# Expert gate/up bias matmuls: one K=64 product per PSUM bank, with a wider one-hot operand built from a new selection table

A Trainium2 kernel in raw Bass, reviewed for correctness before it was run.

## The reference

~~~python
import math
import jax, jax.numpy as jnp
from jax import lax
import numpy as np
D_MODEL = 1024
BATCH = 1
SEQ = 256
DEPTH = 1
CHUNK = 64
RNN_WIDTH = 1024
RNN_BLOCKS = 16
RNN_BLOCK_DIM = RNN_WIDTH // RNN_BLOCKS
CONV_WIDTH = 4
LRU_C = 8.0
FOX_HEADS = 16
FOX_HEAD_DIM = 64
FOX_WIDTH = FOX_HEADS * FOX_HEAD_DIM
QUERY_BLOCK = 128
N_BRANCHES = 2
IN_COLS = 2 * RNN_WIDTH + 3 * FOX_WIDTH + FOX_HEADS + N_BRANCHES * D_MODEL
N_EXPERTS = 32
TOP_K = 4
D_FF = 1024
SWIGLU_LIMIT = 7.0
SWIGLU_ALPHA = 1.702
RMS_EPS = 1e-6
kernel_name = "hybrid_rglru_fox_moe_block"
def rmsnorm(x, g):
    xf = x.astype(jnp.float32)
    y = xf * lax.rsqrt(jnp.mean(xf * xf, axis=-1, keepdims=True) + RMS_EPS)
    return (y * g.astype(jnp.float32)).astype(x.dtype)
def causal_depthwise_conv(x, w, b):
    c = x.shape[-1]
    y = lax.conv_general_dilated(
        x, w[:, None, :].astype(x.dtype), window_strides=(1,),
        padding=[(CONV_WIDTH - 1, 0)],
        dimension_numbers=("NWC", "WIO", "NWC"), feature_group_count=c)
    return y + b.astype(x.dtype)
def _lin_combine(left, right):
    a_l, b_l = left
    a_r, b_r = right
    return a_l * a_r, a_r * b_l + b_r
def rg_lru(xc, w_rg, b_rg, w_ig, b_ig, lru_lambda):
    bsz, s, r = xc.shape
    xb = xc.reshape(bsz, s, RNN_BLOCKS, RNN_BLOCK_DIM)
    gate_r = jnp.einsum('bshi,hij->bshj', xb, w_rg).reshape(bsz, s, r) + b_rg
    gate_i = jnp.einsum('bshi,hij->bshj', xb, w_ig).reshape(bsz, s, r) + b_ig
    rt = jax.nn.sigmoid(gate_r.astype(jnp.float32))
    it = jax.nn.sigmoid(gate_i.astype(jnp.float32))
    log_a = -LRU_C * rt * jax.nn.softplus(-lru_lambda.astype(jnp.float32))
    a = jnp.exp(log_a)
    mult = jnp.sqrt(-jnp.expm1(2.0 * log_a))
    bterm = mult * (it * xc.astype(jnp.float32))
    nc = s // CHUNK
    a_c = a.reshape(bsz, nc, CHUNK, r).transpose(1, 0, 2, 3)
    b_c = bterm.reshape(bsz, nc, CHUNK, r).transpose(1, 0, 2, 3)
    def step(h0, ab):
        ac, bc = ab
        acum, bcum = lax.associative_scan(_lin_combine, (ac, bc), axis=1)
        h = acum * h0[:, None, :] + bcum
        return h[:, -1, :], h
    h0 = jnp.zeros((bsz, r), jnp.float32)
    _, hs = lax.scan(step, h0, (a_c, b_c))
    return hs.transpose(1, 0, 2, 3).reshape(bsz, s, r)
def forgetting_attention(q, k, v, cum_logf):
    s = q.shape[2]
    scale = 1.0 / math.sqrt(FOX_HEAD_DIM)
    outs = []
    for i in range(s // QUERY_BLOCK):
        q0 = i * QUERY_BLOCK
        q1 = q0 + QUERY_BLOCK
        logits = jnp.einsum('bhqd,bhkd->bhqk', q[:, :, q0:q1].astype(jnp.float32),
                            k[:, :, :q1].astype(jnp.float32)) * scale
        logits = logits + (cum_logf[:, :, q0:q1, None] - cum_logf[:, :, None, :q1])
        qpos = jnp.arange(q0, q1)[:, None]
        kpos = jnp.arange(q1)[None, :]
        logits = jnp.where(kpos <= qpos, logits, -jnp.inf)
        p = jax.nn.softmax(logits, axis=-1).astype(v.dtype)
        outs.append(jnp.einsum('bhqk,bhkd->bhqd', p, v[:, :, :q1]))
    return jnp.concatenate(outs, axis=2)
def moe_ffn(h, w_router, b_router, w_gate_up, b_gate_up, w_down, b_down):
    bsz, s, d = h.shape
    t = h.reshape(bsz * s, d)
    logits = (t @ w_router).astype(jnp.float32) + b_router.astype(jnp.float32)
    top_v, top_i = lax.top_k(logits, TOP_K)
    top_w = jax.nn.softmax(top_v, axis=-1)
    combine = jnp.sum(jax.nn.one_hot(top_i, N_EXPERTS, dtype=jnp.float32) * top_w[..., None], axis=1)
    combine = combine.astype(h.dtype)
    out = jnp.zeros_like(t)
    for e in range(N_EXPERTS):
        gu = t @ w_gate_up[e] + b_gate_up[e]
        gate = jnp.minimum(gu[:, :D_FF], SWIGLU_LIMIT)
        up = jnp.clip(gu[:, D_FF:], -SWIGLU_LIMIT, SWIGLU_LIMIT)
        glu = gate * jax.nn.sigmoid(SWIGLU_ALPHA * gate)
        y = ((up + 1.0) * glu) @ w_down[e] + b_down[e]
        out = out + combine[:, e:e + 1] * y
    return out.reshape(bsz, s, d)
def setup_inputs(seed: int = 0) -> dict:
    key = jax.random.key(seed)
    ks = jax.random.split(key, 24)
    f32 = jnp.float32
    nrm = lambda k, shape, scale: jax.random.normal(k, shape, f32) * scale
    u = jax.random.uniform(ks[9], (RNN_WIDTH,), f32, 0.9, 0.999)
    sig_l = u ** (1.0 / LRU_C)
    lru_lambda = jnp.log(sig_l) - jnp.log1p(-sig_l)
    return {
        "x": nrm(ks[0], (BATCH, SEQ, D_MODEL), 1.0),
        "g_mix": 1.0 + nrm(ks[1], (D_MODEL,), 0.02),
        "w_in": nrm(ks[2], (D_MODEL, IN_COLS), D_MODEL ** -0.5),
        "conv_w": nrm(ks[3], (CONV_WIDTH, RNN_WIDTH), CONV_WIDTH ** -0.5),
        "conv_b": nrm(ks[4], (RNN_WIDTH,), 0.01),
        "w_rg": nrm(ks[5], (RNN_BLOCKS, RNN_BLOCK_DIM, RNN_BLOCK_DIM), RNN_BLOCK_DIM ** -0.5),
        "b_rg": nrm(ks[6], (RNN_WIDTH,), 0.01),
        "w_ig": nrm(ks[7], (RNN_BLOCKS, RNN_BLOCK_DIM, RNN_BLOCK_DIM), RNN_BLOCK_DIM ** -0.5),
        "b_ig": nrm(ks[8], (RNN_WIDTH,), 0.01),
        "lru_lambda": lru_lambda,
        "b_f": 2.0 + nrm(ks[10], (FOX_HEADS,), 0.1),
        "w_lru_out": nrm(ks[11], (RNN_WIDTH, D_MODEL), RNN_WIDTH ** -0.5),
        "w_fox_out": nrm(ks[12], (FOX_WIDTH, D_MODEL), FOX_WIDTH ** -0.5),
        "w_o": nrm(ks[13], (D_MODEL, D_MODEL), D_MODEL ** -0.5),
        "g_ffn": 1.0 + nrm(ks[14], (D_MODEL,), 0.02),
        "w_router": nrm(ks[15], (D_MODEL, N_EXPERTS), D_MODEL ** -0.5),
        "b_router": nrm(ks[16], (N_EXPERTS,), 0.01),
        "w_gate_up": nrm(ks[17], (N_EXPERTS, D_MODEL, 2 * D_FF), D_MODEL ** -0.5),
        "b_gate_up": nrm(ks[18], (N_EXPERTS, 2 * D_FF), 0.01),
        "w_down": nrm(ks[19], (N_EXPERTS, D_FF, D_MODEL), D_FF ** -0.5),
        "b_down": nrm(ks[20], (N_EXPERTS, D_MODEL), 0.01),
        "g_final": 1.0 + nrm(ks[21], (D_MODEL,), 0.02),
    }
def reference(x, g_mix, w_in, conv_w, conv_b, w_rg, b_rg, w_ig, b_ig, lru_lambda, b_f,
              w_lru_out, w_fox_out, w_o, g_ffn, w_router, b_router, w_gate_up, b_gate_up,
              w_down, b_down, g_final):
    bsz, s, _ = x.shape
    for _layer in range(DEPTH):
        h = rmsnorm(x, g_mix)
        proj = h @ w_in
        o = 0
        lru_x = proj[..., o:o + RNN_WIDTH]; o += RNN_WIDTH
        lru_gate = proj[..., o:o + RNN_WIDTH]; o += RNN_WIDTH
        q = proj[..., o:o + FOX_WIDTH]; o += FOX_WIDTH
        k = proj[..., o:o + FOX_WIDTH]; o += FOX_WIDTH
        v = proj[..., o:o + FOX_WIDTH]; o += FOX_WIDTH
        f_logit = proj[..., o:o + FOX_HEADS]; o += FOX_HEADS
        gate_lru = proj[..., o:o + D_MODEL]; o += D_MODEL
        gate_fox = proj[..., o:o + D_MODEL]
        xc = causal_depthwise_conv(lru_x, conv_w, conv_b)
        hr = rg_lru(xc, w_rg, b_rg, w_ig, b_ig, lru_lambda)
        y_lru = (hr * jax.nn.gelu(lru_gate.astype(jnp.float32), approximate=True)).astype(x.dtype)
        to_heads = lambda z: z.reshape(bsz, s, FOX_HEADS, FOX_HEAD_DIM).transpose(0, 2, 1, 3)
        logf = jax.nn.log_sigmoid(f_logit.astype(jnp.float32) + b_f.astype(jnp.float32))
        cum_logf = jnp.cumsum(logf, axis=1).transpose(0, 2, 1)
        attn = forgetting_attention(to_heads(q), to_heads(k), to_heads(v), cum_logf)
        y_fox = attn.transpose(0, 2, 1, 3).reshape(bsz, s, FOX_WIDTH)
        merged = (jax.nn.sigmoid(gate_lru) * (y_lru @ w_lru_out)
                  + jax.nn.sigmoid(gate_fox) * (y_fox @ w_fox_out))
        x = x + merged @ w_o
        x = x + moe_ffn(rmsnorm(x, g_ffn), w_router, b_router, w_gate_up, b_gate_up, w_down, b_down)
    return rmsnorm(x, g_final)
_drawn_inputs = setup_inputs
def setup_inputs(seed=0):
    import zlib
    import numpy as np
    out = dict(_drawn_inputs(seed))
    spreads = {}
    factors = {'b_rg': 26.616, 'b_ig': 25.74, 'b_gate_up': 8.0, 'b_down': 8.0, 'g_final': 20.972}
    for name, (base, spread) in spreads.items():
        noise = np.random.default_rng([zlib.crc32(name.encode()), seed]).standard_normal(out[name].shape)
        drawn = base * np.exp(spread * noise) if base else spread * noise
        out[name] = __import__('jax').numpy.asarray(drawn.astype(out[name].dtype))
    for name, factor in factors.items():
        out[name] = (out[name] * factor).astype(out[name].dtype)
    return out
~~~

## The kernel before

This version passed the check below.

Parts that the change does not touch are left out, as marked.

~~~python
import math
from contextlib import ExitStack
import numpy as np
import concourse.bass as bass
from concourse import mybir
F32 = mybir.dt.float32
F32R = mybir.dt.float32r
I32 = mybir.dt.int32
ALU = mybir.AluOpType
ACT = mybir.ActivationFunctionType
AX = mybir.AxisListType
P = 128
S, D = 256, 1024
TT = S // P
KT = D // P
HEADS, HD = 16, 64
N_EXP, TOP_K, FF = 32, 4, 1024
CONV = 4
RMS_EPS = 1e-6
LRU_C = 8.0
LIMIT, ALPHA = 7.0, 1.702
MASKED = -1e30
BIG = 3.0e38
CC = 256
CHUNK = 2048
MIX_RING = 5
SLOTS = 64
ROUNDS = S // SLOTS
PAIRS = N_EXP // 2
GU_CHUNKS, DN_CHUNKS = KT, KT // 2
EXP_CHUNKS = GU_CHUNKS + DN_CHUNKS
ALL_CHUNKS = N_EXP * EXP_CHUNKS
C_LRU, C_K, C_Q, C_V, C_LG, C_GL, C_GF, C_WL, C_WF, C_WO = (4 * i for i in range(10))
MIX_CHUNKS = 40
W_IN_COL = {C_LRU: 0, C_K: 3072, C_Q: 2048, C_V: 4096, C_LG: 1024, C_GL: 5136, C_GF: 6160}
F_COL = 5120
# ... lines 37 to 39 left out
ORDER = together(0) + [(e, c) for e in range(2, N_EXP - 2) for c in range(EXP_CHUNKS)] + together(N_EXP - 2)
PLACE = {ec: q for q, ec in enumerate(ORDER)}
SCRATCH = 1024
N_PLACES = 24
PAIR_AT = [0, 2, 4, 6, 8, 10, 20, 22, 12, 14, 16, 18]
SINGLES = 12
QUAD_AT = [0, 4, 8, 20, 12]
FIRST = [p + i for p in PAIR_AT for i in range(2)]
COMB_AT = 16
QUAD_FROM, QUAD_TO = EXP_CHUNKS * 8, EXP_CHUNKS * (N_EXP - 4)
# ... lines 50 to 62 left out
LOADS = plan()
BY_HALVES = range(N_PLACES - 4, N_PLACES)
FIRST_AGAIN = range(N_PLACES, N_PLACES + 4)
AFTER, COUNT, LOAD_OF, PLACE_OF, TOTAL = [], [], {}, {}, [0] * N_PLACES
# ... lines 67 to 74 left out
EARLY = {12: 0, 14: 1, 16: 2, 18: 3, 20: 4, 22: 5, 24: 6, 29: 7, 33: 8, 36: 9, 37: 10, 38: 11}
IDLE_PLACES = range(16, 20)
LAST_USE = max(h for h, p in PLACE_OF.items() if p in IDLE_PLACES)
BDN_LOAD = next(i for i, (h, _, _) in enumerate(LOADS) if h >= 12 * EXP_CHUNKS)
NVEC = 72
V_GMIX, V_CONVW, V_CONVB, V_BRG, V_BIG, V_LAM, V_GFFN = 0, 8, 40, 48, 56, 64, 72
def hybrid_block(nc, x, g_mix, w_in, conv_w, conv_b, w_rg, b_rg, w_ig, b_ig, lru_lambda, b_f,
# ... lines 82 to 84 left out
    with ctx:
        def sb(name, shape, dt=F32):
            return ctx.enter_context(nc.sbuf_tensor(name, shape, dt))
        def bank(name):
            return ctx.enter_context(nc.psum_tensor(name, [P, 512], F32))
        def sem(name):
            return ctx.enter_context(nc.semaphore(name))
        def alias(name, shape, dt, at):
            return nc.alloc_sbuf_tensor_at(name, shape, dt, offset=at)
        BUF = 4 * CHUNK
        PADDED = 4 * KT * (S + CONV - 1)
        slab_bytes = 26 * BUF + PADDED
        sb("slab", [P, slab_bytes // 4])
        where = [nc.sbuf_base - slab_bytes]
        def take(n=BUF):
# ... lines 100 to 102 left out
        def room(name, n):
            sb(name, [P, n // 4])
            return nc.sbuf_base - n
        in_order = ["spare", "spare2", "spare3", "spare4", "spare5", "spare6", "spare7", "lg", "k", "v", "q", "att", "xc", "mix2",
# ... lines 107 to 120 left out
        XC = alias("XC", [P, KT, S], F32, xc_at)
        r_at, i_at = at["r"], at["i"]
        R = alias("R", [P, KT, S], F32, r_at)
        I = alias("I", [P, KT, S], F32, i_at)
        y_hi = alias("y_hi", [P, KT, S], F32R, r_at)
        y_lo = alias("y_lo", [P, KT, S], F32R, i_at)
        LG = alias("LG", [P, KT, S], F32, lg_at)
        Q = alias("Q", [P, KT, S], F32, q_at)
        K = alias("K", [P, KT, S], F32, k_at)
        V = alias("V", [P, TT, D], F32, v_at)
        gl_at = take()
        GL = alias("GL", [P, KT, S], F32, gl_at)
        GF = alias("GF", [P, KT, S], F32, lp_at)
        probs_at = at["att"]
        L = alias("L", [P, 2, 3 * P], F32, probs_at)
        PT = alias("PT", [P, 2, 3 * P], F32, probs_at + 4 * 2 * 3 * P)
        bias_at = room("bias", 4 * 512)
        bias = [alias(f"bias{i}", [P, 3 * P], F32, b) for i, b in enumerate((bias_at, probs_at + 2 * 4 * 2 * 3 * P))]
        decay_rows = nc.dram_tensor("decay_rows", [HEADS, 3 * P], F32, kind="Internal").ap()
        ident = sb("ident", [P, P])
        pick = sb("pick", [P, N_EXP + 2])
        rows = alias("rows", [NVEC, P], F32, bias_at + 4 * 3 * P)
        vec = sb("vec", [P, NVEC + KT])
        wr_at = room("wr_room", 4 * KT * N_EXP)
        wr = alias("wr", [P, KT, N_EXP], F32, wr_at)
        iota = sb("iota", [P, 2, SLOTS])
        stat = sb("stat", [P, 96])
        lam = sb("lam", [P, 5, KT])
        bf = sb("bf", [HEADS, 1])
        brt = sb("brt", [P, N_EXP])
        epsc = sb("epsc", [P, 1])
        flag = sb("flag", [1, 4])
        flag_i = sb("flag_i", [1, 1], I32)
        def flat(t):
            return t[:, :, :].rearrange("p a b -> p (a b)")
        gate_w = flat(GL)[:, 0:1024].rearrange("p (j o) -> p j o", j=KT)
        wf = flat(V)[:, 0:KT * 2 * HEADS].rearrange("p (k n) -> p k n", k=KT)
        f_parts = LG[:, 2, :]
        fz = flat(LG)[0:HEADS, 0:2048].rearrange("p (n s) -> p n s", n=8)
        cumf = fz[:, 7, :]
# ... lines 161 to 181 left out
        def h2T_at(k):
            return x_sb[:, k % 2, k // 2 * S:(k // 2 + 1) * S] if k < KT - 2 else h2T_tail[:, k % 2, :]
        bgu = alias("bgu", [P, 512], F32, bias_at)
        bdn = slot[IDLE_PLACES[2]][0:N_EXP, 0:D]
        combT = slot[IDLE_PLACES[2]][0:N_EXP, D:D + S]
        gfin_b = slot[IDLE_PLACES[0]][:, 0:D]
        junk = [slot[IDLE_PLACES[0]][:, D:2 * D], yo[:, 1, :]]
        gate = flat(x_sb)[:, 0:512]
        selW = flat(x_sb)[:, 512:1024].rearrange("p (t i n) -> p t i n", t=TT, i=2)
        up = flat(x_sb)[:, 1024:1536]
        actT = gate.rearrange("p (j h s) -> p j h s", h=2, s=SLOTS)
        actT_late = flat(x_sb)[:, 512:1024].rearrange("p (j h s) -> p j h s", h=2, s=SLOTS)
        Y = flat(x_sb)[:, 1536:2048]
        actT_first = Y.rearrange("p (j h s) -> p j h s", h=2, s=SLOTS)
        Y_last = flat(GL)[:, 0:512]
        hg = flat(GL)[:, 0:1024].rearrange("p (k i s) -> p k i s", k=KT, i=2)
        selWT = flat(GL)[:, 1024:1536].rearrange("p (i n) -> p i n", i=2)
        sel = flat(GL)[:, 1536:1792].rearrange("p (t i s) -> p t i s", t=TT, i=2)
        onehot = alias("onehot", [P, 2, SLOTS], F32, wr_at)
        EW = N_EXP + TOP_K
        lg, rep, top8, msk, expw = (sb(n, [P, TT, w]) for n, w in (("lg", EW), ("rep", EW), ("top8", 8), ("msk", N_EXP), ("expw", N_EXP)))
        tri, ones = (alias(n, [P, P], F32, at)[:, :] for n, at in (("tri", gl_at + 4 * 1024), ("ones", gl_at + 4 * (1024 + P))))
        comb = flat(GL)[:, 1920:1920 + TT * N_EXP].rearrange("p (t e) -> p t e", t=TT)
        pos = flat(GL)[:, 1792:1792 + TT * N_EXP].rearrange("p (t e) -> p t e", t=TT)
        sq = [flat(GL)[:, 0:CC], flat(GL)[:, CC:2 * CC]]
        g2 = alias("g2", [2, 4 * P], F32, lg_at)
        gain = vec[:, V_GFFN:V_GFFN + KT].rearrange("p (i m) -> p m i", i=4)
        nothing = stat[:, 68:69]
        pj = [bank("pj0"), bank("pj1")]
        acc_pair = [ctx.enter_context(nc.psum_tensor(n, [P, 1024], F32)) for n in ("s", "pt")]
        ps, (pt, po) = ([both[:, 0:512], both[:, 512:1024]] for both in acc_pair)
        ga, gb = bank("ga"), bank("gb")
        ob = [po, ga]
        gate_banks = [ps, [ga, gb]]
        v_banks = [[pj[0], po], [pj[1], gb]]
        xT_bank = [ps[0], ps[1], pt, po]
        acc = [[ps[0], ps[1]], [pt, po]]
        sig_first, sig = ps[0], pj[0]
        quarter_bank = [ga, gb, ps[0], ps[1]]
        pos_at = [bank[:, 256:256 + N_EXP] for bank in (ga, pj[1])]
        mix_loaded = [sem(f"mix{i}_loaded") for i in range(MIX_RING)]
        loaded = [sem(f"slot{i}_loaded") for i in range(N_PLACES)]
        x_loaded = [sem(f"x{t}_loaded") for t in range(TT)]
        rows_loaded, gatew_loaded, small_loaded, late_loaded = (
            sem(n) for n in ("rows_loaded", "gatew_loaded", "small_loaded", "late_loaded"))
        ident_ready, pick_ready, preset, prefix_ready = (
            sem(n) for n in ("ident_ready", "pick_ready", "preset", "prefix_ready"))
        decay_stored, bias_masked = sem("decay_stored"), sem("bias_masked")
        bias_loaded = [sem(f"bias{i}_loaded") for i in range(2)]
# ... lines 231 to 255 left out
        sel_first, gathered_early, first_by_act, first_by_dve = sem("sel_first"), sem("gathered_early"), sem("first_by_act"), sem("first_by_dve")
        sel_ready, selw_ready, onehot_ready, gathered, hga_ready, hgb_ready, gate_ready, up_ready, sig_ready, glu_ready, act_ready = (
            sem(n) for n in ("sel_ready", "selw_ready", "onehot_ready", "gathered", "hga_ready", "hgb_ready", "gate_ready",
                             "up_ready", "sig_ready", "glu_ready", "act_ready"))
        selw_transposed, selwt_ready, act_transposed, actT_ready, y_ready, scattered = (
# ... lines 261 to 283 left out
        def _(sp):
# ... lines 285 to 305 left out
            def load_expert(load):
# ... lines 307 to 315 left out
                else:
                    sp.dma_start(to[:, :].rearrange("p (m x) -> p m x", m=2),
                                 w_down[bass.ds(e, 1), :, :].rearrange("e (m p i) n -> p (e m) (i n)", m=2, p=P)).then_inc(loaded[p], 16)
            def load_bias(head):
                if head >= 2:
                    sp.wait_ge(logits_ready, head - 1)
                sp.dma_start(bias[head % 2][:, :], decay_rows[head:head + 1, :].broadcast_to([P, 3 * P])).then_inc(bias_loaded[head % 2], 16)
            for c in range(MIX_CHUNKS):
                if c == 4:
# ... lines 325 to 327 left out
                    sp.dma_start(wr[:, :, :].rearrange("p (m i) n -> p m (i n)", i=4),
                                 w_router.rearrange("(m p i) n -> p m (i n)", p=P, i=4)).then_inc(small_loaded, 16)
                    sp.dma_start(brt[:, :], b_router.rearrange("(a n) -> a n", a=1).broadcast_to([P, N_EXP])).then_inc(small_loaded, 16)
                if c in EARLY:
                    load_expert(EARLY[c])
# ... lines 333 to 358 left out
            for q in range(4):
                sp.dma_start(bgu[q * N_EXP:(q + 1) * N_EXP, :], b_gate_up[:, q * 512:(q + 1) * 512]).then_inc(late_loaded, 16)
            for load in range(len(EARLY) + 1, BY_HALVES[0]):
                load_expert(load)
# ... lines 363 to 384 left out
            for part, landed in enumerate((loaded[p], end_loaded)):
                cols = slice(part * CHUNK // 2, (part + 1) * CHUNK // 2)
                sp.dma_start(slot[p][:, cols], load_src(*ORDER[h], 1)[:, cols]).then_inc(landed, 16)
            sp.dma_start(gfin_b, g_final.rearrange("(a n) -> a n", a=1).broadcast_to([P, D])).then_inc(norm_loaded, 16)
            sp.wait_ge(flag_ready, 1)
            over = sp.value_load(flag_i[0:1, 0:1], min_val=0, max_val=1)
# ... lines 391 to 404 left out
        def _(g):
# ... lines 406 to 414 left out
            for r0 in range(0, P, N_EXP):
# ... lines 416 to 419 left out
                else:
                    ins.then_inc(pick_ready, 1)
            g.iota(iota[:, :, :], pattern=[[0, 2], [1, SLOTS]], base=1, channel_multiplier=0,
                   allow_small_or_imprecise_dtypes=True).then_inc(pick_ready, 1)
            g.wait_ge(first_hi_rear, 1)
            g.tensor_tensor(w_lo[0][:, KT // 2:, :], mix[0][:, CHUNK // 2:].rearrange("p (k n) -> p k n", k=KT // 2),
# ... lines 426 to 439 left out
        def _(act):
# ... lines 441 to 600 left out
            for c in range(4):
# ... lines 602 to 608 left out
                    if c:
                        act.wait_ge(sumsq2, TT * (c - 1) + t + 1)
                    act.activation(sq[t].rearrange("p (i n) -> p i n", i=4), strips(c)[:, t, :, :], ACT.Square,
                                   accum_out=stat[:, 48 + 4 * t + c:49 + 4 * t + c]).then_inc(sumsq2, 1)
                    if c == 3:
                        act.wait_ge(h2T_psum, 3 + 2 * t)
                        act.activation(x_sb[:, :, 2 * CC + t * P:2 * CC + (t + 1) * P],
                                       acc[1][0][:, :].rearrange("p (a b) -> p a b", a=2)[:, :, t * P:(t + 1) * P],
                                       ACT.Identity).then_inc(h2T_ready, 1)
                        act.wait_ge(sumsq2_ready, t + 1)
                        act.activation(stat[:, 22 + t:23 + t], stat[:, 20 + t:21 + t], ACT.Sqrt, scale=1.0 / D,
                                       bias=epsc[:, 0:1]).then_inc(rms2, 1)
                if c == 2:
                    for half in range(2):
                        act.wait_ge(h2T_psum, half + 1)
                        act.activation(x_sb[:, :, half * CC:(half + 1) * CC], acc[0][half][:, :].rearrange("p (a b) -> p a b", a=2),
                                       ACT.Identity).then_inc(h2T_ready, 1)
                    act.activation(nothing, epsc[:, 0:1], ACT.Sqrt).then_inc(table_sets, 1)
            act.wait_ge(pick_ready, 1)
            act.wait_ge(router_psum, TT)
            act.activation(onehot[:, :, :], pick[:, 0:2].unsqueeze(2).broadcast_to([P, 2, SLOTS]), ACT.Identity).then_inc(onehot_ready, 1)
            act.wait_ge(table_sets, 1)
            act.activation(nothing, epsc[:, 0:1], ACT.Exp).then_inc(table_sets, 1)
            for t in range(TT):
                act.wait_ge(neg_top, t + 1)
                act.activation(expw[:, t, :], lg[:, t, TOP_K:], ACT.Exp, bias=stat[:, 30 + t:31 + t]).then_inc(exp_top, 1)
            act.wait_ge(vec_ready, 2)
            def hg_copy(p):
                act.wait_ge(gathered, p * 2 + 1)
                for k in range(KT // 2):
                    ins = act.activation(hg[:, k, :, :], ga[:, k * P:(k + 1) * P].rearrange("p (i s) -> p i s", i=2), ACT.Identity,
                                         scale=gain[:, k // 4, k % 4:k % 4 + 1])
                ins.then_inc(hga_ready, 1)
            def sigmoid_of(n, to=sig):
                act.wait_ge(gate_ready, n + 1)
                act.activation(to[:, :], gate, ACT.Sigmoid, scale=ALPHA).then_inc(sig_ready, 1)
            def actT_copy(n, to=actT, src=pj[0]):
                act.wait_ge(act_transposed, n + 1)
                act.activation(to, src[:, :].rearrange("p (j h s) -> p j h s", h=2, s=SLOTS), ACT.Identity).then_inc(actT_ready, 1)
            def selWT_copy(p, src=pj[1]):
                act.wait_ge(selw_transposed, p + 1)
                act.activation(selWT, src[:, :].rearrange("p (i n) -> p i n", i=2), ACT.Identity).then_inc(selwt_ready, 1)
# ... lines 651 to 672 left out
            for n in range(2, N_EXP - 1):
# ... lines 674 to 680 left out
                if n % 2 == 0:
                    if n:
                        act.wait_ge(scattered, TT * n)
                    selWT_copy(n // 2, ga if n == N_EXP - 2 else pj[1])
                if n < N_EXP - 2:
                    Y_copy(n)
                if n == COMB_AT:
                    act.wait_ge(combT_psum, 1)
                    act.activation(combT, pj[0][0:N_EXP, 0:S], ACT.Identity).then_inc(combT_ready, 1)
            sigmoid_of(N_EXP - 1)
            actT_copy(N_EXP - 1)
# ... lines 692 to 729 left out
        def _(dve):
# ... lines 731 to 755 left out
            def split_lower(c):
# ... lines 757 to 759 left out
                for half, ready in ((slice(0, KT // 2), lo_front_ready), (slice(KT // 2, KT), lo_back_ready)):
                    if c == 1:
                        dve.wait_ge(hi_ready if half.start else second_hi_front, 1)
                    if c == 0:
                        dve.wait_ge(first_hi, 1)
# ... lines 765 to 836 left out
            wr_rows = wr[:, :, :].rearrange("p (m i) n -> p m i n", i=4)
            v.tensor_tensor(wr_rows, wr_rows, gain.unsqueeze(3).broadcast_to([P, 2, 4, N_EXP]), ALU.mult).then_inc(wr_ready, 1)
            split_lower(10)
            half_log1p_end(fz[:, 3, :], fz[:, 4, :], fz[:, 5, :])
# ... lines 841 to 918 left out
            for c in range(3):
                dve.wait_ge(branch_gates, 3)
                dve.wait_ge(chunk_done, C_WF + c + 1)
                v.tensor_tensor(tmp, pj[c % 2][:, :].rearrange("p (a s) -> p a s", a=2),
                                GF[:, 2 * c:2 * c + 2, :], ALU.mult).then_inc(dve_evac, 1)
                dve.wait_ge(dve_evac, 4 + c + 1)
                v.tensor_tensor(mg[:, 2 * c:2 * c + 2, :], mg[:, 2 * c:2 * c + 2, :], tmp, ALU.add).then_inc(merged_ready, 1)
                dve.wait_ge(merged_ready, c + 1)
                split_lower(C_WF + c + 2)
                dve.wait_ge(m_hi_ready, c + 1)
                v.tensor_tensor(y_lo[:, 2 * c:2 * c + 2, :], mg[:, 2 * c:2 * c + 2, :],
                                y_hi[:, 2 * c:2 * c + 2, :].bitcast(F32), ALU.subtract).then_inc(m_lo_ready, 1)
            for j in (KT - 2, KT - 1):
                if j == KT - 2:
                    dve.wait_ge(half_chunk, 1)
                    link(v.tensor_tensor(tmp[:, 0, :], pj[1][:, 0:S], GF[:, j, :], ALU.mult))
                else:
                    dve.wait_ge(chunk_done, C_WF + 4)
                    v.tensor_tensor(tmp[:, 1, :], gb[:, 0:S], GF[:, j, :], ALU.mult).then_inc(dve_evac, 1)
                    dve.wait_ge(dve_evac, 8)
                v.tensor_tensor(mg[:, j, :], mg[:, j, :], tmp[:, j % 2, :], ALU.add).then_inc(merged_ready, 1)
                dve.wait_ge(merged_ready, j - 2)
                dve.wait_ge(m_hi_ready, j - 2)
                v.tensor_tensor(y_lo[:, j, :], mg[:, j, :], y_hi[:, j, :].bitcast(F32), ALU.subtract).then_inc(m_lo_ready, 1)
            def build_onehot(p):
                v.tensor_copy(onehot[:, :, :], pick[:, bass.ds(p * 2, 2)].unsqueeze(2).broadcast_to([P, 2, SLOTS])).then_inc(onehot_ready, 1)
            split_lower(C_WO + 1)
            link(v.memset(lg[:, :, 0:TOP_K], BIG))
            for c in range(3):
                dve.wait_ge(chunk_done, C_WO + c + 1)
                v.tensor_tensor(strips(c).rearrange("q t i n -> q t n i"),
                                x_sb[:, :, c * CC:(c + 1) * CC].rearrange("q t (n i) -> q t n i", i=4),
                                pj[c % 2][:, :].rearrange("q (t n i) -> q t n i", t=TT, i=4), ALU.add).then_inc(dve_evac, 1)
                if C_WO + c + 2 < MIX_CHUNKS:
                    split_lower(C_WO + c + 2)
            def add_last(t):
                v.tensor_tensor(strips(3)[:, t, :, :].rearrange("q i n -> q n i"),
                                x_sb[:, t, 3 * CC:].rearrange("q (n i) -> q n i", i=4),
                                pj[1 - t][:, t * CC:(t + 1) * CC].rearrange("q (n i) -> q n i", i=4), ALU.add).then_inc(x2_last, 1)
            def copy_h2T(t):
                dve.wait_ge(h2T_psum, 4 + 2 * t)
                cols = slice(t * P, (t + 1) * P)
                v.tensor_copy(h2T_tail[:, :, cols], acc[1][1][:, :].rearrange("p (a b) -> p a b", a=2)[:, :, cols]).then_inc(h2T_last, 1)
            def sum_squares(t):
# ... lines 963 to 992 left out
            def combine_weights():
# ... lines 994 to 996 left out
                link(v.reciprocal(stat[:, 34:36], stat[:, 32:34]))
                v.tensor_tensor(comb, expw[:, :, :], stat[:, 34:36].unsqueeze(2).broadcast_to([P, TT, N_EXP]), ALU.mult).then_inc(comb_ready, 1)
                dve.wait_ge(comb_ready, 1)
            def find_overflow():
                dve.wait_ge(maxT_psum, 1)
                link(v.reduce_max(flag[0:1, 0:1], po[0:1, 0:P], AX.X))
                link(v.tensor_scalar(flag[0:1, 1:2], flag[0:1, 0:1], float(SLOTS) + 0.5, None, ALU.is_gt))
                v.tensor_copy(flag_i[0:1, 0:1], flag[0:1, 1:2]).then_inc(flag_ready, 1)
            def select(p, t):
# ... lines 1006 to 1020 left out
            def build_sel_at(p, marks):
                v.tensor_tensor(sel, iota[:, :, :].unsqueeze(1).broadcast_to([P, TT, 2, SLOTS]),
                                pos[:, :, bass.ds(p * 2, 2)].unsqueeze(3).broadcast_to([P, TT, 2, SLOTS]),
                                ALU.is_equal).then_inc(marked, 1)
                dve.wait_ge(marked, marks + 1)
                v.tensor_tensor(sel.rearrange("p t i s -> p t (i s)"), sel.rearrange("p t i s -> p t (i s)"),
                                stat[:, 26:28].unsqueeze(2).broadcast_to([P, TT, P]), ALU.mult).then_inc(sel_ready, 1)
            def weigh_sel_at(p, marks):
                wide = [P, 2, 2, SLOTS]
                halves = [selW[:, t, :, :].rearrange("p i (u s) -> p i u s", u=2) for t in range(TT)]
                for t in range(TT):
                    v.tensor_tensor(halves[t], iota[:, :, :].unsqueeze(1).broadcast_to(wide),
                                    pos[:, t, bass.ds(p * 2, 2)].unsqueeze(2).unsqueeze(3).broadcast_to(wide),
                                    ALU.is_equal).then_inc(marked, 1)
                dve.wait_ge(marked, marks + 3)
                for t in range(TT):
                    ins = v.tensor_tensor(halves[t], halves[t],
                                          comb[:, t, bass.ds(p * 2, 2)].unsqueeze(2).unsqueeze(3).broadcast_to(wide), ALU.mult)
                ins.then_inc(selw_ready, 1)
            def hg_copy(p):
                dve.wait_ge(gathered, p * 2 + 2)
                v.tensor_tensor(hg[:, KT // 2:, :, :].rearrange("p i e s -> p i (e s)"),
                                gb[:, :].rearrange("p (i n) -> p i n", i=4),
                                gain[:, 1, :].unsqueeze(2).broadcast_to([P, KT // 2, P]), ALU.mult).then_inc(hgb_ready, 1)
            def glu_of(n, chunks=None, sig=sig):
                dve.wait_ge(chunk_done, n * EXP_CHUNKS + (MIX_CHUNKS + GU_CHUNKS) if chunks is None else chunks)
                v.tensor_scalar(gate, pj[0][:, :], LIMIT, None, ALU.min).then_inc(gate_ready, 1)
                v.tensor_scalar(up, pj[1][:, :], LIMIT, -LIMIT, ALU.min, ALU.max).then_inc(up_ready, 1)
                dve.wait_ge(gate_ready, n + 1)
                dve.wait_ge(sig_ready, n + 1)
                v.tensor_tensor(gate, gate, sig[:, :], ALU.mult).then_inc(glu_ready, 1)
                dve.wait_ge(up_ready, n + 1)
                dve.wait_ge(glu_ready, n + 1)
                v.scalar_tensor_tensor(up, up, 1.0, gate, ALU.add, ALU.mult).then_inc(act_ready, 1)
            dve.wait_ge(pick_ready, 2)
            positions(0)
            select(0, 0).then_inc(sel_first, 1)
            rms_inverse(1)
            logits(1)
            mask(1)
            negate_top(0)
            negate_top(1)
            positions(1)
            select(0, 1).then_inc(sel_ready, 1)
            combine_weights()
            v.tensor_reduce(stat[:, 36:37], pos[:, :, :], AX.XY, ALU.max).then_inc(maxp_ready, 1)
            def first_copy(j, ready):
                v.tensor_tensor(hg[:, 2 * j:2 * j + 2, :, :].rearrange("p k i s -> p k (i s)"),
                                quarter_bank[j][:, 0:2 * P].rearrange("p (k n) -> p k n", k=2),
                                gain[:, j // 2, j % 2 * 2:j % 2 * 2 + 2].unsqueeze(2).broadcast_to([P, 2, P]), ALU.mult).then_inc(ready, 1)
            dve.wait_ge(gathered_early, 2)
            first_copy(1, first_by_dve)
            weigh_sel(0)
# ... lines 1074 to 1095 left out
            with dve.If(over > 0):
                with dve.Fori(1, ROUNDS) as r:
                    dve.wait_ge(scattered, r * (TT * N_EXP))
                    v.tensor_scalar(pos[:, :, 0:N_EXP], pos[:, :, 0:N_EXP], -float(SLOTS), None,
                                    ALU.add).then_inc(moe_round, 1)
                    with dve.Fori(0, PAIRS) as p:
# ... lines 1102 to 1115 left out
            def final(t, h):
                cols = slice(h * 512, (h + 1) * 512)
                v.scalar_tensor_tensor(yo[:, t, cols], acc[t][h][:, :], stat[:, 44 + t:45 + t], gfin_b[:, cols],
                                       ALU.mult, ALU.mult).then_inc(final_ready, 1)
            def mean_of_half(t, half):
                return v.tensor_scalar(stat[:, 72 + t:73 + t], half, 1.0 / D, RMS_EPS, ALU.mult, ALU.add)
            dve.wait_ge(norm_loaded, 32)
# ... lines 1123 to 1137 left out
        def _(pe):
            mm = nc.tensor.matmul
            pe.wait_ge(ident_ready, 1)
            def stay_awake(count, to=pj[1]):
                for _ in range(count):
                    mm(to[:, 0:P], ident[:, :], ident[:, :], start=True, stop=True)
# ... lines 1144 to 1214 left out
            def first_chunk():
                front, rear = range(0, KT // 2), range(KT // 2, KT)
                def product(w, x_, k, first=False, end=False):
                    for a in range(2):
                        last = mm((pj[0], gb)[a][:, 0:S], w[0][:, k, a * P:(a + 1) * P], x_[:, k, :], start=first, stop=end)
# ... lines 1220 to 1260 left out
            def sum_f_parts():
                pe.wait_ge(f_parts_ready, 1)
                pe.wait_ge(pick_ready, 1)
                mm(po[0:2 * HEADS, 0:S], pick[:, 0:2 * HEADS], f_parts, start=True, stop=True).then_inc(f_psum, 1)
            for c in range(KT):
                chunk(C_K + c)
# ... lines 1267 to 1344 left out
            def last_chunk():
# ... lines 1346 to 1348 left out
                for t in range(TT):
                    for k in range(KT):
# ... lines 1351 to 1364 left out
                        for n, (w, x_) in enumerate(((w_hi[b], y_hi), (w_hi[b], y_lo), (w_lo[r], y_hi))):
                            last = mm(pj[b - t][:, t * CC:(t + 1) * CC], x_[:, k, t * P:(t + 1) * P], w[:, k, :],
                                      start=(k == 0 and n == 0), stop=(k == KT - 1 and n == 2))
                        if k == (KT - 1, KT // 2 - 1)[t]:
# ... lines 1369 to 1385 left out
            pe.wait_ge(mask_ready, 1)
            mm(pos_at[0], tri, msk[:, 0, :], start=True, stop=True).then_inc(pos_psum, 1)
            mm(pos_at[1], ones, msk[:, 0, :], start=True, stop=False)
            pe.wait_ge(h2T_ready, 4)
            route(2, 1)
            pe.wait_ge(h2T_last, 2)
            route(3, 1).then_inc(router_psum, 1)
            def transpose_max():
                pe.wait_ge(maxp_ready, 1)
                nc.tensor.transpose(po[0:1, 0:P], stat[:, 36:37], ident[:, :]).then_inc(maxT_psum, 1)
            def add_residual(t, h):
                mm(acc[t][h][:, :], ident[:, :], as_read(x2)[:, t, h, :, :].rearrange("q i n -> q n i"), start=False, stop=True,
                   skip_group_check=True)
            def gather_half(b):
                for k in range(b * KT // 2, (b + 1) * KT // 2):
                    for t in range(TT):
                        last = mm((ga, gb)[b][:, k % 4 * P:(k % 4 + 1) * P], x2[:, t, k * P:(k + 1) * P], sel[:, t, :, :],
                                  start=(t == 0), stop=(t == TT - 1))
                last.then_inc(gathered, 1)
            def gate_up_bias(i, start=True):
                for q in range(4):
                    h, r = SLOTS * (q % 2), slice(q * N_EXP, (q + 1) * N_EXP)
                    mm(pj[q // 2][h:h + SLOTS, :], onehot[r, i, :], bgu[r, :], start=start, stop=False, skip_group_check=not start,
                       tile_position=(q * N_EXP, h))
            def gate_up(i, chunk_at, pair=None, between=None):
                if pair != 0:
                    gate_up_bias(i)
                for c in range(GU_CHUNKS):
                    w = chunk_at(c)
                    if between:
                        between(c)
                    if pair == 0 and c == 3:
                        gather_tile(2, 1)
                        gather_tile(3, 1)
                    if pair == 0 and c % 4 < 2:
                        pe.wait_ge(first_by_act, c // 2 + c % 2 + 1)
                    elif pair == 0 and c % 2 == 0:
                        pe.wait_ge(first_by_dve, c // 4 + 1)
                    if pair == 0 and c == 2:
                        pe.wait_ge(late_loaded, 64)
                        pe.wait_ge(onehot_ready, 1)
                        gate_up_bias(0, start=False)
                    if c == KT // 2 and pair:
                        pe.wait_ge(hgb_ready, pair)
                    for q in range(4):
                        h = SLOTS * (q % 2)
                        last = mm(pj[q // 2][h:h + SLOTS, :], hg[:, c, i, :], w[:, q * 512:(q + 1) * 512],
                                  start=(pair == 0 and c == 0), stop=(c == GU_CHUNKS - 1), skip_group_check=(pair == 0))
                        if pair == 0 and c < len(FIRST_AGAIN) and q == 1:
                            last.then_inc(gates_read, 1)
                    last.then_inc(chunk_done, 1)
            def transpose_selW(to=pj[1]):
                for i in range(2):
                    for t in range(TT):
                        last = nc.tensor.transpose(to[:, (i * TT + t) * P:(i * TT + t + 1) * P], selW[:, t, i, :], ident[:, :])
                last.then_inc(selw_transposed, 1)
            def transpose_act(to=pj[0]):
                for j in range(4):
                    last = nc.tensor.transpose(to[:, j * P:(j + 1) * P],
                                               up.rearrange("p (r i) -> p i r", i=4)[:, j, :], ident[:, :])
                last.then_inc(act_transposed, 1)
            def transpose_comb():
                for t in range(TT):
                    last = nc.tensor.transpose(pj[0][0:N_EXP, t * P:(t + 1) * P], comb[:, t, :], ident[:, :])
                last.then_inc(combT_psum, 1)
            def add_down_bias(t):
                for h in range(2):
                    mm(acc[t][h][:, :], combT[:, t * P:(t + 1) * P], bdn[:, h * 512:(h + 1) * 512], start=False, stop=True,
                       skip_group_check=True)
            def down(i, chunk_at, actT=actT, to=gb, which=range(DN_CHUNKS), second_half=None):
                for c in which:
                    w = chunk_at(GU_CHUNKS + c)
                    for a in range(2):
# ... lines 1459 to 1461 left out
                        for q in range(2):
                            h = SLOTS * q
                            last = mm(to[h:h + SLOTS, :], actT[:, f % 4, f // 4, :],
                                      w[:, a * D + q * 512:a * D + (q + 1) * 512], start=(f == 0), stop=(f == KT - 1))
                    last.then_inc(chunk_done, 1)
            def scatter(i, t, first=False, Y=Y, signal=None):
                for q in range(2):
                    h = SLOTS * q
                    last = mm(acc[t][q][:, :], selWT[h:h + SLOTS, i, t * P:(t + 1) * P], Y[h:h + SLOTS, :],
                              start=first, stop=True, skip_group_check=True)
                    if signal and q == 0:
# ... lines 1473 to 1483 left out
            pe.wait_ge(mask_ready, 2)
            mm(pos_at[1], tri, msk[:, 1, :], start=False, stop=True).then_inc(pos_psum, 1)
            gather_tile(1, 0)
            gather_tile(3, 0)
# ... lines 1488 to 1524 left out
            for n in range(2, N_EXP - 1):
# ... lines 1526 to 1528 left out
                if i == 0:
                    pe.wait_ge(hga_ready, p)
                    pe.wait_ge(onehot_ready, p + 1)
                else:
                    pe.wait_ge(selwt_ready, p + 1)
# ... lines 1534 to 1582 left out
            with pe.If(over > 0):
                with pe.Fori(1, ROUNDS) as r:
                    with pe.Fori(0, PAIRS) as p:
# ... lines 1586 to 1590 left out
                        pe.wait_ge(hgb_ready, pair)
                        pe.wait_ge(onehot_ready, pair + 1)
                        for i in range(2):
                            n = r * N_EXP + p * 2 + i
# ... lines 1595 to 1610 left out
_INS = ["x", "g_mix", "w_in", "conv_w", "conv_b", "w_rg", "b_rg", "w_ig", "b_ig", "lru_lambda", "b_f", "w_lru_out",
        "w_fox_out", "w_o", "g_ffn", "w_router", "b_router", "w_gate_up", "b_gate_up", "w_down", "b_down", "g_final"]
def kernel(**inputs):
# ... lines 1614 to 1617 left out
    for name in _INS:
        a = np.ascontiguousarray(inputs[name])
        arrays[f"in_{name}"] = a
        args.append(nc.dram_tensor(f"in_{name}", a.shape, mybir.dt.from_np(a.dtype), kind="ExternalInput").ap())
    out = nc.dram_tensor("out_0", inputs["x"].shape, F32, kind="ExternalOutput").ap()
# ... lines 1623 to 1626 left out
~~~

## The change

The gate/up bias of each expert was added by four K=32 matmuls, one for each 64-partition half of `pj[0]` and `pj[1]`. The change replaces them with two K=64 matmuls that each cover a whole bank. For this, `onehot` gains a column group for each half, [P, 4, SLOTS], expanded from a table `half_pick` that selects both the expert row and the half. The `pick_ready` thresholds rise by one on ScalarE and VectorE so that both wait for the table. PE then issues half as many bias matmuls for each expert.

~~~diff
--- before.py
+++ after.py
@@ -138,8 +138,9 @@
         bias = [alias(f"bias{i}", [P, 3 * P], F32, b) for i, b in enumerate((bias_at, probs_at + 2 * 4 * 2 * 3 * P))]
         decay_rows = nc.dram_tensor("decay_rows", [HEADS, 3 * P], F32, kind="Internal").ap()
         ident = sb("ident", [P, P])
         pick = sb("pick", [P, N_EXP + 2])
+        half_pick = sb("half_pick", [P, N_EXP, 2])
         rows = alias("rows", [NVEC, P], F32, bias_at + 4 * 3 * P)
         vec = sb("vec", [P, NVEC + KT])
         wr_at = room("wr_room", 4 * KT * N_EXP)
         wr = alias("wr", [P, KT, N_EXP], F32, wr_at)
@@ -196,9 +197,9 @@
         Y_last = flat(GL)[:, 0:512]
         hg = flat(GL)[:, 0:1024].rearrange("p (k i s) -> p k i s", k=KT, i=2)
         selWT = flat(GL)[:, 1024:1536].rearrange("p (i n) -> p i n", i=2)
         sel = flat(GL)[:, 1536:1792].rearrange("p (t i s) -> p t i s", t=TT, i=2)
-        onehot = alias("onehot", [P, 2, SLOTS], F32, wr_at)
+        onehot = alias("onehot", [P, 4, SLOTS], F32, wr_at)
         EW = N_EXP + TOP_K
         lg, rep, top8, msk, expw = (sb(n, [P, TT, w]) for n, w in (("lg", EW), ("rep", EW), ("top8", 8), ("msk", N_EXP), ("expw", N_EXP)))
         tri, ones = (alias(n, [P, P], F32, at)[:, :] for n, at in (("tri", gl_at + 4 * 1024), ("ones", gl_at + 4 * (1024 + P))))
         comb = flat(GL)[:, 1920:1920 + TT * N_EXP].rearrange("p (t e) -> p t e", t=TT)
@@ -623,11 +624,12 @@
                         act.wait_ge(h2T_psum, half + 1)
                         act.activation(x_sb[:, :, half * CC:(half + 1) * CC], acc[0][half][:, :].rearrange("p (a b) -> p a b", a=2),
                                        ACT.Identity).then_inc(h2T_ready, 1)
                     act.activation(nothing, epsc[:, 0:1], ACT.Sqrt).then_inc(table_sets, 1)
-            act.wait_ge(pick_ready, 1)
+            act.wait_ge(pick_ready, 2)
             act.wait_ge(router_psum, TT)
-            act.activation(onehot[:, :, :], pick[:, 0:2].unsqueeze(2).broadcast_to([P, 2, SLOTS]), ACT.Identity).then_inc(onehot_ready, 1)
+            act.activation(onehot[:, :, :].rearrange("p (i h) s -> p i h s", i=2),
+                           half_pick[:, 0:2, :].unsqueeze(3).broadcast_to([P, 2, 2, SLOTS]), ACT.Identity).then_inc(onehot_ready, 1)
             act.wait_ge(table_sets, 1)
             act.activation(nothing, epsc[:, 0:1], ACT.Exp).then_inc(table_sets, 1)
             for t in range(TT):
                 act.wait_ge(neg_top, t + 1)
@@ -940,9 +942,10 @@
                 dve.wait_ge(merged_ready, j - 2)
                 dve.wait_ge(m_hi_ready, j - 2)
                 v.tensor_tensor(y_lo[:, j, :], mg[:, j, :], y_hi[:, j, :].bitcast(F32), ALU.subtract).then_inc(m_lo_ready, 1)
             def build_onehot(p):
-                v.tensor_copy(onehot[:, :, :], pick[:, bass.ds(p * 2, 2)].unsqueeze(2).broadcast_to([P, 2, SLOTS])).then_inc(onehot_ready, 1)
+                v.tensor_copy(onehot[:, :, :].rearrange("p (i h) s -> p i h s", i=2),
+                              half_pick[:, bass.ds(p * 2, 2), :].unsqueeze(3).broadcast_to([P, 2, 2, SLOTS])).then_inc(onehot_ready, 1)
             split_lower(C_WO + 1)
             link(v.memset(lg[:, :, 0:TOP_K], BIG))
             for c in range(3):
                 dve.wait_ge(chunk_done, C_WO + c + 1)
@@ -1051,9 +1054,9 @@
                 v.tensor_tensor(gate, gate, sig[:, :], ALU.mult).then_inc(glu_ready, 1)
                 dve.wait_ge(up_ready, n + 1)
                 dve.wait_ge(glu_ready, n + 1)
                 v.scalar_tensor_tensor(up, up, 1.0, gate, ALU.add, ALU.mult).then_inc(act_ready, 1)
-            dve.wait_ge(pick_ready, 2)
+            dve.wait_ge(pick_ready, 3)
             positions(0)
             select(0, 0).then_inc(sel_first, 1)
             rms_inverse(1)
             logits(1)
@@ -1402,12 +1405,12 @@
                         last = mm((ga, gb)[b][:, k % 4 * P:(k % 4 + 1) * P], x2[:, t, k * P:(k + 1) * P], sel[:, t, :, :],
                                   start=(t == 0), stop=(t == TT - 1))
                 last.then_inc(gathered, 1)
             def gate_up_bias(i, start=True):
-                for q in range(4):
-                    h, r = SLOTS * (q % 2), slice(q * N_EXP, (q + 1) * N_EXP)
-                    mm(pj[q // 2][h:h + SLOTS, :], onehot[r, i, :], bgu[r, :], start=start, stop=False, skip_group_check=not start,
-                       tile_position=(q * N_EXP, h))
+                for b in range(2):
+                    half = slice(b * 2 * N_EXP, (b + 1) * 2 * N_EXP)
+                    mm(pj[b][:, :], onehot[half, 2 * i:2 * i + 2, :].rearrange("p h s -> p (h s)"), bgu[half, :], start=start,
+                       stop=False, skip_group_check=not start)
             def gate_up(i, chunk_at, pair=None, between=None):
                 if pair != 0:
                     gate_up_bias(i)
                 for c in range(GU_CHUNKS):
~~~

## The check

The check is the build for the chip, then a run in the instruction-level simulator with its race detector on. The run must end, and the outputs must be finite and agree with the reference within bounds. The ways it can end:

A. it passes
B. a data race: two accesses to the same memory (SBUF, PSUM or DRAM) that nothing orders, a PSUM bank conflict among them
C. a semaphore race: a wait that different increments can meet, or an increment or clear that is not ordered with a wait and can change what the wait sees
D. deadlock or hang: instructions wait on each other for ever, whether the build finds the cycle, the simulator stops, or the run times out
E. NaN or inf turns up in an output or on the way
F. wrong values: finite, but they differ from the reference by more than the check allows
G. a read of memory that was never written or still holds another tile's data, or an access out of bounds
H. the build refuses the kernel: no space, an operand or instruction that the hardware rules do not allow, or a check of the builder such as low-precision accumulation
I. the chip stops the program with an error

## The review, before the run

**`half_pick`: who writes it (least trusted).** The buffer is new: `half_pick = sb("half_pick", [P, N_EXP, 2])`.
- Its readers are the ScalarE activation that builds the first `onehot`, and `build_onehot` on VectorE.
- No hunk writes it. The natural producer is the GpSimd block, which builds `pick` and `iota`.
- The hunk offsets show that this block did not change. The second hunk starts at -196/+197 and the third at -623/+624, so no line was added between them. Unchanged code cannot name a buffer that did not exist before.
- The table is therefore never written.

**`pick_ready`: increments against waits.** The visible increments are the `else: ins.then_inc(pick_ready, 1)` that closes the `pick` loop, and the one on `g.iota(...)`.
- The old waits were 1 (PE, ScalarE: `pick` complete) and 2 (VectorE: `iota` too). They fit exactly two increments. If the `else` branch fired on several loop trips, the wait for 1 would not have covered all of `pick`.
- The new waits are 2 on ScalarE and 3 on VectorE. They fit three producers in the order `pick`, `half_pick`, `iota`, but only two exist.
- `dve.wait_ge(pick_ready, 3)` therefore sees 2 for ever. It stands outside any branch, before `positions(0)`, so every run meets it.

**What happens in time.**
- The calls after the VectorE wait are listed without a gap: `positions(0)`, `select(0, 0)`, `rms_inverse(1)`, `logits(1)`, `mask(1)`. `copy_h2T` and the first `mask` must come before it.
- PE can therefore finish `route(3, 1).then_inc(router_psum, 1)`.
- ScalarE's wait for 2 is met by `pick` plus `iota`, which is the wrong pair. `act.wait_ge(router_psum, TT)` is met as well.
- The activation then copies unwritten bytes, which are NaN in the simulator, into `onehot`. If the simulator stops at that instruction, the report is a NaN or an uninitialised read.
- Otherwise ScalarE goes on to `neg_top`. `negate_top` comes after the VectorE wait, so ScalarE stops there. PE stops at `pe.wait_ge(sel_first, 1)`, since `select(0, 0)` never runs. SP cannot pass `flag_ready`. All of them hang on VectorE.

**`onehot` over `wr`.** It now takes 4·64·4 = 1024 bytes, exactly `wr_room` (4·8·32). The activation overwrites all of `wr`, but waits for both `router_psum` increments, so the router matmuls have read it. Safe.

**Matmul shapes.** `onehot[half, 2*i:2*i+2, :]` flattens to [64, 128], and `bgu[half, :]` is [64, 512]. Both start at partition 0 or 64, and the output is one full bank. Rows 0-31 of a half serve q=2b and rows 32-63 serve q=2b+1. The arithmetic would match the old four products if the table held `p%32==e and (p//32)%2==h`. Safe in intent.

**PSUM written-bits.** For later pairs, the full-bank `start=True` clears all four quadrants once, and the half-bank gate products then accumulate. For pair 0 the bias has `start=False` after each half was opened at `c == 0`, so it adds. This agrees with the Trainium skill's PSUM page on zero regions. The group checker now sees a group opened on 128 partitions and closed on 64-partition pieces; this leaves a small doubt.

**Table width.** `pick` has N_EXP+2 columns while `half_pick` has N_EXP entries. A call of `build_onehot` one pair ahead, at p = 16, would run past the end. The unseen calls leave this open.

**Space.** The table adds 256 bytes per partition to an SBUF that is nearly full. The slab alone takes 221,280 of 229,376. The visible allocations still appear to fit.

**Numerics.** With a correct table the products are the same one-hot selections. No concern.

Chances: A 3%, B 1%, C 2%, D 46%, E 20%, F 1%, G 21%, H 5%, I 1%.

Forecast: D

## The result

The version read memory that it had not written, or went out of bounds.

~~~text
RuntimeError: Attempt to read data for sbuf tensor half_pick (id: 41) accessed memory that's uninitialized
~~~

## The repair

A later version passed the same check. Against the failing version:

~~~diff
--- before.py
+++ after.py
@@ -414,18 +414,28 @@
                             pattern=[[-1, P]], channel_multiplier=1).then_inc(ident_ready, 1)
             link(g.memset(pick[:, :], 0.0))
             for r0 in range(0, P, N_EXP):
                 ins = g.affine_select(out=pick[:, 0:N_EXP], in_=pick[:, 0:N_EXP], compare_op=ALU.not_equal, fill=1.0, base=-r0,
                                       pattern=[[-1, N_EXP]], channel_multiplier=1)
                 if r0 < P - N_EXP:
                     link(ins)
                 else:
                     ins.then_inc(pick_ready, 1)
+            link(g.memset(half_pick[:, :, :], 0.0))
+            g.wait_ge(pick_ready, 1)
+            for b in range(4):
+                block_rows = slice(b * N_EXP, (b + 1) * N_EXP)
+                ins = g.tensor_copy(half_pick[block_rows, :, b % 2], pick[block_rows, 0:N_EXP])
+                if b < 3:
+                    link(ins)
+                else:
+                    ins.then_inc(pick_ready, 1)
+            g.wait_ge(pick_ready, 2)
             g.iota(iota[:, :, :], pattern=[[0, 2], [1, SLOTS]], base=1, channel_multiplier=0,
                    allow_small_or_imprecise_dtypes=True).then_inc(pick_ready, 1)
             g.wait_ge(first_hi_rear, 1)
             g.tensor_tensor(w_lo[0][:, KT // 2:, :], mix[0][:, CHUNK // 2:].rearrange("p (k n) -> p k n", k=KT // 2),
                             w_hi[0][:, KT // 2:, :].bitcast(F32), ALU.subtract).then_inc(first_lo_back, 1)
             for head in range(HEADS):
                 g.wait_ge(bias_loaded[head % 2], 16 * (head // 2 + 1))
                 ends = bias[head % 2][:, :].rearrange("p (b n) -> p b n", b=3)[:, 0:3:2, :]
                 g.affine_select(out=ends, in_=ends, compare_op=ALU.is_ge, fill=MASKED, base=0, pattern=[[0, 2], [-1, P]],
~~~

## Why

**The fault.** The change allocates a table and adds two readers, but no writer. The allocation is `half_pick = sb("half_pick", [P, N_EXP, 2])`. The readers are the ScalarE activation that fills `onehot` from `half_pick[:, 0:2, :]`, and the VectorE helper `build_onehot`. No hunk of the change touches the GpSimd block that builds `pick` and `iota`. Code left as it was cannot write a buffer that did not exist before.

**The semaphore counts.** The repair prints the GpSimd lines that build `pick` and `iota`. Without its added lines, the printed code gives `pick_ready` two increments: one from the last `affine_select` on `pick`, and one from `g.iota(...)`. The change raised the ScalarE wait from 1 to 2 and the VectorE wait from 2 to 3. Those numbers fit three producers.

**Order of events.**
1. GpSimd finishes `pick` and then `iota`, so `pick_ready` reaches 2.
2. VectorE comes to `dve.wait_ge(pick_ready, 3)` and can go no further.
3. ScalarE passes `act.wait_ge(pick_ready, 2)`. The count is met by `pick` and `iota`, although the wait was meant to cover the table.
4. In the lines printed just before `route(3, 1).then_inc(router_psum, 1)`, PE waits for the first `mask_ready` increment and the `h2T` copies. The calls printed after the VectorE wait begin with `positions(0)` and include `mask(1)` but not the first mask. Nothing printed therefore holds PE up at that wait.
5. ScalarE passes `act.wait_ge(router_psum, TT)` and reads `half_pick[:, 0:2, :]`. The simulator stops with "accessed memory that's uninitialized".

The stalled VectorE is a second consequence of the same omission. The run ended at the bad read, so no hang was reported. A hang is what the counts predict if that read had been let through (not run).

**The repair.** These lines supply the missing producer:
- `link(g.memset(half_pick[:, :, :], 0.0))` writes every element.
- The four `g.tensor_copy(half_pick[block_rows, :, b % 2], pick[block_rows, 0:N_EXP])` put the one-hot rows in place. On partition 32b+e, entry e is 1 in column b % 2 and everything else is 0. That is the selection the K=64 matmuls need.
- The `then_inc(pick_ready, 1)` on the last copy brings the increments to three, so VectorE's wait for 3 can be met.
- `g.wait_ge(pick_ready, 1)` orders the copies after the finished `pick`.
- `g.wait_ge(pick_ready, 2)` holds `iota` until the last copy has finished. The copies' increment comes before `iota`'s, so a count of 2 means `pick` and `half_pick`, which is what ScalarE waits for.

This cures the fault; it does not merely silence the check. The table gets its true contents, and the repaired version also passed the comparison with the reference. Every added line serves the table or its ordering. The `iota` instruction itself is unchanged.

**What the evidence does not settle.** The message names the tensor but not the instruction. The ScalarE activation is the reader that the order of the code points to. The calls of `build_onehot` lie in lines left out, so their place is inferred. The body of `link` is not printed either. No run shows whether the check would pass without one or other of the two added waits.

## On a chip

Yes. By the counts in the code, VectorE would wait for a third `pick_ready` increment that nothing printed makes, and the Trainium skill's page on debugging hangs lists an unsatisfiable semaphore wait as a cause of a hang. ScalarE, which VectorE's wait does not hold up, would fill `onehot` with whatever bytes lay in `half_pick`, so the selection could not be trusted even with the wait lowered (not run).

## The review in hindsight

The review named the cause outright: "The table is therefore never written." It also counted two `pick_ready` increments against waits of 2 and 3, and saw that `pick` and `iota` would let ScalarE through. It chose another letter.

The step that went wrong is the order of the two symptoms. It wrote "If the simulator stops at that instruction, the report is a NaN or an uninitialised read. Otherwise ScalarE goes on to `neg_top`", and then gave the second branch its largest share, 46% against 41% for E and G together. That choice rests, without a check, on a read of never-written bytes passing unreported.

Its own trace had shown that neither `act.wait_ge(pick_ready, 2)` nor `act.wait_ge(router_psum, TT)` depends on what VectorE does after its stalled wait. By that trace the read would execute. The stall of VectorE does not stop ScalarE, so a fault raised by that reachable read ends the run before every engine is stuck. G at 21% against D at 46% did not follow from that trace.

Its closing of the `onehot` alias, the matmul shapes and the space was borne out: the repair changes none of them, and the repaired version passes.

## What to carry to other kernels

When a change adds a buffer, find the line that writes it before judging anything else; an allocation with readers alone is a fault even if every shape is right. When a wait threshold rises, count the increments again: a count can be met by the wrong producer on one engine and never be met on another. When one omission causes both a stall and a bad read, ask whether the bad read is reachable without the stalled engine, for then it can be reported before the stall. Where several producers share one semaphore and a wait takes less than their total, order their increments so that its count names one definite set of finished work.
